# A change to a kernel

A Trainium2 kernel in Tile. Each change is traced through the code before it is run; then its result is given, and at the end why.

## The inputs

From the reference program:

~~~python
D_MODEL = 1024
BATCH = 1
SEQ = 2048
DEPTH = 1
HEAD_DIM = 64
N_HEADS_GROUP = 4
GROUP_WIDTH = N_HEADS_GROUP * HEAD_DIM
N_MIXERS = 4
D_MIX = N_MIXERS * GROUP_WIDTH
D_PLE = 256
RWKV_DECAY_RANK = 32
RWKV_ICL_RANK = 32
RWKV_GATE_RANK = 64
RWKV_GN_EPS = 64e-5
RWKV_WIDTHS = (GROUP_WIDTH, GROUP_WIDTH, GROUP_WIDTH, RWKV_DECAY_RANK, RWKV_ICL_RANK, RWKV_GATE_RANK)
D_IN_A = 3 * GROUP_WIDTH + RWKV_DECAY_RANK + RWKV_ICL_RANK + RWKV_GATE_RANK
GLA_KEY_DIM = 32
GLA_QK_WIDTH = N_HEADS_GROUP * GLA_KEY_DIM
GLA_GATE_RANK = 16
GLA_TAU = 16.0
GLA_CHUNK = 64
GLA_WIDTHS = (GLA_QK_WIDTH, GLA_QK_WIDTH, GROUP_WIDTH, GLA_GATE_RANK, GROUP_WIDTH)
D_IN_B = 2 * GLA_QK_WIDTH + 2 * GROUP_WIDTH + GLA_GATE_RANK
MLSTM_CONV = 4
MLSTM_CHUNK = 64
MLSTM_WIDTHS = (GROUP_WIDTH, GROUP_WIDTH, GROUP_WIDTH, GROUP_WIDTH, N_HEADS_GROUP, N_HEADS_GROUP)
D_IN_C = 4 * GROUP_WIDTH + 2 * N_HEADS_GROUP
MLA_Q_RANK = 256
MLA_KV_RANK = 128
MLA_NOPE = 64
MLA_ROPE = 32
TOP_K = 2
~~~

The reference program's inputs, by name, type and shape:

~~~text
x: float32 [1, 2048, 1024]
p: float32 [1, 1, 2048, 256]
positions: int32 [1, 2048]
w_in: float32 [1, 1024, 3128]
rwkv_mu: float32 [1, 896]
rwkv_w0: float32 [1, 256]
rwkv_w_up: float32 [1, 32, 256]
rwkv_a0: float32 [1, 256]
rwkv_a_up: float32 [1, 32, 256]
rwkv_g_up: float32 [1, 64, 256]
rwkv_k_k: float32 [1, 256]
rwkv_k_a: float32 [1, 256]
rwkv_r_k: float32 [1, 4, 64]
rwkv_gn_g: float32 [1, 256]
rwkv_gn_b: float32 [1, 256]
gla_alpha_up: float32 [1, 16, 128]
gla_alpha_b: float32 [1, 128]
gla_norm_g: float32 [1, 256]
mlstm_conv_w: float32 [1, 4, 512]
mlstm_conv_b: float32 [1, 512]
mlstm_i_b: float32 [1, 4]
mlstm_f_b: float32 [1, 4]
mlstm_norm_g: float32 [1, 256]
mla_q_norm_g: float32 [1, 256]
mla_w_uq: float32 [1, 256, 384]
mla_kv_norm_g: float32 [1, 128]
mla_w_ukv: float32 [1, 128, 512]
w_out: float32 [1, 1024, 1024]
ln1_g: float32 [1, 1024]
ln1_b: float32 [1, 1024]
moe_w_rg: float32 [1, 1024, 4]
moe_b_rg: float32 [1, 4]
moe_w_re: float32 [1, 1024, 32]
moe_b_re: float32 [1, 32]
moe_w_gate: float32 [1, 32, 1024, 512]
moe_w_up: float32 [1, 32, 1024, 512]
moe_w_down: float32 [1, 32, 512, 1024]
ple_w_gate: float32 [1, 1024, 1024]
ple_b_gate: float32 [1, 1024]
ple_w: float32 [1, 256, 1024]
ln2_g: float32 [1, 1024]
ln2_b: float32 [1, 1024]
~~~

## The kernel

This version passes the check below. Parts that the changes do not touch are left out, as marked.

~~~python
import itertools
import types
from contextlib import ExitStack
import concourse.bass as bass
import concourse.tile as tile
from concourse import mybir
F32 = mybir.dt.float32
F32R = mybir.dt.float32r
BF = mybir.dt.bfloat16
I32 = mybir.dt.int32
U32 = mybir.dt.uint32
AF = mybir.ActivationFunctionType
OP = mybir.AluOpType
# ... lines 14 to 16 left out
S = 2048
D = 1024
# ... lines 19 to 23 left out
class Layer:
    def __init__(self, ctx, tc, I):
        self.ctx, self.tc, self.nc, self.I = ctx, tc, tc.nc, I
        self.consts = ctx.enter_context(tc.tile_pool(name="consts", bufs=1))
        self.dram = ctx.enter_context(tc.tile_pool(name="scratch", bufs=1, space=DRAM))
        self.sm = ctx.enter_context(tc.tile_pool(name="small", bufs=2))
# ... lines 30 to 32 left out
        self.ident = self.consts.tile([128, 128], F32, name="ident")
        nc.gpsimd.tensor_scalar(self.ident, self.jmp, 0.0, None, op0=OP.is_equal)
    def pool(self, ctx, name, bufs=1, **kw):
        return ctx.enter_context(self.tc.tile_pool(name=name, bufs=bufs, reuse_waits="tile", **kw))
    QL = None
    def split(self, src, hi, lo, scale=None, eng=None):
        nc = self.nc
        if scale is None:
            nc.scalar.copy(hi, src)
            (eng and nc.gpsimd or nc.vector).tensor_sub(lo, src, hi.bitcast(F32))
        else:
            nc.scalar.activation(hi, src, AF.Copy, scale=scale)
            nc.vector.scalar_tensor_tensor(lo, src, scale, hi.bitcast(F32), op0=OP.mult, op1=OP.subtract)
    def mm3(self, out, lh, ll, rh, rl, start, stop):
        nc = self.nc
        nc.tensor.matmul(out, lh, rh, start=start, stop=False)
        nc.tensor.matmul(out, lh, rl, start=False, stop=False)
        nc.tensor.matmul(out, ll, rh, start=False, stop=stop)
    def rsqrt(self, v, y, n, tag):
        nc = self.nc
        t = self.sm.tile([128, n], F32, name="rs_t" + tag)
        ti = t.bitcast(I32)
        p = v.shape[0]
        nc.vector.tensor_scalar(ti[:p], v.bitcast(I32), 1, None, op0=OP.logical_shift_right)
        nc.vector.tensor_scalar(y.bitcast(I32), ti[:p], -1.0, float(0x5F3759DF), op0=OP.mult, op1=OP.add)
        for _ in range(3):
            nc.vector.tensor_mul(t[:p], y, y)
            nc.vector.scalar_tensor_tensor(t[:p], t[:p], -0.5, v, op0=OP.mult, op1=OP.mult)
            nc.vector.scalar_tensor_tensor(y, t[:p], 1.5, y, op0=OP.add, op1=OP.mult)
    FM = {"r0": (0, 128), "r1": (128, 128), "k0": (256, 128), "k1": (384, 128),
          "v0": (512, 128), "v1": (640, 128), "lora": (768, 128), "gq": (896, 128),
          "gk": (1024, 128), "mq0": (1680, 128), "mq1": (1808, 128), "mk0": (1936, 128),
          "mk1": (2064, 128), "cq0": (2712, 128), "cq1": (2840, 128), "ckv": (2968, 128)}
    SHIFT = {"r0": 0, "r1": 1, "k0": 2, "k1": 3, "v0": 4, "v1": 5, "lora": 6}
    TM = {"gv": 1152, "gg": 1424, "mv": 2192, "mo": 2448}
    RWKV_BLOCKS = [("f", "lora", "r0"), ("f", "r1", "k0"), ("f", "k1", "v0"), ("f", "v1", "misc")]
    GM_BLOCKS = [("f", "gq", "gk"), ("t", "gv"), ("t", "gg"), ("f", "mq0", "mq1"), ("f", "mk0", "mk1"), ("t", "mv"), ("t", "mo")]
    MLA_BLOCKS = [("f", "cq0", "cq1"), ("f", "ckv", None)]
    def proj_scratch(self):
        self.u = {}
        for h in range(2):
            for n in list(self.FM) + ["misc"]:
                self.u[n, h] = self.dram.tile([128 if n != "misc" else 64, HALF], F32, name=f"u_{n}_{h}")
            for n in self.TM:
                self.u[n, h] = self.dram.tile([HALF, 256], F32, name=f"u_{n}_{h}")
# ... lines 78 to 82 left out
    def proj(self, h, blocks):
# ... lines 84 to 86 left out
        banks = itertools.cycle((pbank,) if h else (pbank, self.abank, self.bbank))
# ... lines 88 to 91 left out
        for q in range(2):
            xh = self.xp.tile([128, 8, 512], F32R, name="xh")
            xl = self.xp.tile([128, 8, 512], F32R, name="xl")
            for tt in range(4):
                t0 = h * HALF + q * 512 + tt * 128
                for k0 in range(0, 8, 4):
                    xt = next(raws)()
                    nc.sync.dma_start(out=xt, in_=x[t0:t0 + 128, k0 * 128:k0 * 128 + 512])
                    p = next(banks)()
                    for k in range(4):
                        nc.tensor.transpose(p[:, k * 128:(k + 1) * 128], xt[:, k * 128:(k + 1) * 128], self.ident)
                    d = slice(tt * 128, (tt + 1) * 128)
                    self.split(p.rearrange("p (k t) -> p k t", k=4), xh[:, k0:k0 + 4, d], xl[:, k0:k0 + 4, d])
# ... lines 105 to 108 left out
        for blk in blocks:
# ... lines 110 to 115 left out
            else:
                cols = [(m * 128, self.FM[n][0], 128) for m, n in enumerate(blk[1:]) if n]
# ... lines 118 to 120 left out
            for k in range(0, 8, 2):
# ... lines 122 to 127 left out
                self.split(raw[:, :, :ncol], wh[:, k:k + 2, :ncol], wl[:, k:k + 2, :ncol])
            if blk[0] == "f":
                for m, n in enumerate(blk[1:]):
# ... lines 131 to 133 left out
                    for q in range(2):
# ... lines 135 to 143 left out
                        elif i is None:
                            nc.scalar.copy(us, p)
                        else:
                            mu = self.mu[:, i:i + 1]
                            nc.scalar.activation(us, p, AF.Copy, scale=self.nmu[:, i:i + 1])
# ... lines 149 to 154 left out
            else:
                n = blk[1]
                for q in range(2):
                    for t2 in range(2):
# ... lines 159 to 168 left out
                        if n in ("gg", "mo"):
                            nc.scalar.activation(us, p, AF.Tanh, scale=0.5)
                        else:
                            nc.scalar.copy(us, p)
# ... lines 173 to 178 left out
    def conv(self, i, p, y, more):
        nc = self.nc
        nc.scalar.activation(y, p, AF.Identity, scale=self.cw[:, i, 3:4], bias=self.cb[:, i:i + 1])
# ... lines 182 to 189 left out
    def bcast_row(self, pool, ap, n, name, scale=None):
        t = pool.tile([128, n], F32, name=name)
        self.nc.sync.dma_start(out=t, in_=dap(ap, 0, [[0, 128], [1, n]]))
        if scale is not None:
            self.nc.vector.tensor_scalar(t, t, scale, None, op0=OP.mult)
# ... lines 195 to 199 left out
    def mixer_consts(self, ctx):
# ... lines 201 to 215 left out
        nc.vector.tensor_copy(self.identb, self.ident)
# ... lines 217 to 239 left out
    def sigmoid(self, out, in_, bias=0.0):
        self.nc.scalar.activation(out, in_, AF.Tanh, bias=bias, scale=0.5)
        self.nc.gpsimd.tensor_scalar(out, out, 0.5, 0.5, op0=OP.mult, op1=OP.add)
    def head_norm(self, yt, nt, eps, center, gain, tag):
# ... lines 244 to 246 left out
        st = self.sm.tile([128, 2, n], F32, name="hn_st" + tag, bufs=1)
# ... lines 248 to 255 left out
        rs = self.sm.tile([128, n], F32, name="hn_rs" + tag, bufs=1)
# ... lines 257 to 384 left out
        nc.scalar.activation(ep, d, AF.Exp, scale=-self.KAP)
        nc.scalar.activation(em, d, AF.Exp, scale=self.KAP)
        RA = e.tile([128, 2, 2, 256], F32, name="ra2")
        BK = e.tile([128, 2, 2, 256], F32, name="bk2")
        for _ in range(self.NORM_LAG):
# ... lines 390 to 458 left out
    def rwkv_a(self, q, tt):
# ... lines 460 to 465 left out
        R = e.tile([128, 4, 128], F32, name="R")
# ... lines 467 to 475 left out
        AM = []
# ... lines 477 to 490 left out
    def rwkv_b(self, q, tt):
        nc, e = self.nc, self.re
        RA, BK, v, f, bon, lo, dtq = self.rw[q]
        R, bk, AM = self.rw.pop((q, tt))
# ... lines 495 to 545 left out
        for cc in range(2):
# ... lines 547 to 550 left out
            if not first:
                x = self.xs[ch % 2]
                src = self.xend if ch == 0 else self.rprev
# ... lines 554 to 644 left out
        nc.scalar.activation(t, t, AF.Exp, scale=-1.0)
        nc.scalar.activation(t, t, AF.Ln, bias=1.0)
# ... lines 647 to 655 left out
        nc.scalar.activation(z, p, AF.Identity, bias=self.alb)
# ... lines 657 to 677 left out
        nc.scalar.activation(ep, la, AF.Exp, scale=1.0 / 16)
        nc.scalar.activation(la, la, AF.Exp, scale=-1.0 / 16)
# ... lines 680 to 700 left out
    def gla(self, q):
# ... lines 702 to 705 left out
        for tt in range(4):
# ... lines 707 to 714 left out
            st = e.tile([128, 4, 128], F32, name="g_am")
# ... lines 716 to 818 left out
    def mlstm_gates(self):
        nc = self.nc
        with ExitStack() as ctx:
# ... lines 822 to 834 left out
            G = w.tile([64, 4, 128], F32, name="mg_G")
# ... lines 836 to 972 left out
    def rope_tables(self):
        nc, sm, e = self.nc, self.sm, self.re
# ... lines 975 to 1008 left out
    def mla_consts(self):
# ... lines 1010 to 1013 left out
        src = I["mla_w_uq"][0].rearrange("(a p) (h c) -> a p h c", p=128, c=96)
# ... lines 1015 to 1024 left out
        src = I["mla_w_ukv"][0].rearrange("p (h b c) -> b p h c", b=2, c=64)
# ... lines 1026 to 1050 left out
    def mla_norms(self, q):
# ... lines 1052 to 1068 left out
        rs = self.sm.tile([128, 2, 4], F32, name="mla_rs")
# ... lines 1070 to 1072 left out
    def mla_latents(self, q, cn, rs):
# ... lines 1074 to 1119 left out
        for t2 in range(2):
# ... lines 1121 to 1126 left out
            nc.scalar.copy(self.v1[:, t0:t0 + 2], p.rearrange("p (t h c) -> p t h c", t=2, h=4))
    def mla_keys(self, hd, q):
# ... lines 1129 to 1132 left out
        self.split(x[0:64], self.kh[hd % 2][0:64, r], self.kl[hd % 2][0:64, r])
    def mla_query(self, hd, q):
# ... lines 1135 to 1142 left out
        self.split(x[0:96], qh[0:96], ql, eng=self.QL)
        self.qs[hd, q] = (qh, ql)
        yield
        nm = self.sm.tile([128, 4], F32, name="mla_nm")
        for tt in range(4):
            t = q * 4 + tt
            m4 = self.sm.tile([128, 4], F32, name="mla_m4")
            nb = t // 4 + 1
            for b in range(nb):
# ... lines 1152 to 1158 left out
                nc.vector.tensor_reduce(m4[:, b:b + 1], p[:, 0:n], axis=AX.X, op=OP.max)
                yield
            nc.vector.tensor_reduce(nm[:, tt:tt + 1], m4[:, 0:nb], axis=AX.X, op=OP.max, negate=True)
        p = self.mbank()
        for tt in range(4):
            nc.tensor.matmul(p[96:97, tt * 128:tt * 128 + 128], nm[:, tt:tt + 1], self.ident, start=True, stop=True)
        nc.scalar.copy(qh[96:97], p[96:97])
        yield
    PTS, SUMS, LAG = 6, (3,), 1
    def mla_pv(self, po, hd, nk, pair):
        for k, c, x in (pair.pop(0), pair.pop(0)):
            self.nc.tensor.matmul(po[k % 2 * 64:k % 2 * 64 + 64, c * 128:512], self.v1[:, k, hd, :], x, start=k < 2,
                                  stop=k >= nk - 2, skip_group_check=True)
    def mla_attend(self, hd, q):
        nc, l = self.nc, self.l
        qh, ql = self.qs.pop((hd, q))
# ... lines 1175 to 1181 left out
        for kt in range(nk):
# ... lines 1183 to 1186 left out
            for i, (a, b) in enumerate(((kh, qh), (kh[0:96], ql), (kl, qh[0:96]))):
# ... lines 1188 to 1205 left out
        nc.scalar.copy(ot, po)
# ... lines 1207 to 1211 left out
        rc = self.sm.tile([128, 4], F32, name="mla_rc")
# ... lines 1213 to 1219 left out
    def mla(self):
# ... lines 1221 to 1223 left out
        for q in range(4):
            if q + self.NORMS < 4:
                ready.append(self.mla_norms(q + self.NORMS))
            self.mla_latents(q, *ready.pop(0))
# ... lines 1228 to 1232 left out
        def lead():
            for i, (hd, q) in enumerate(blocks):
                while keys and keys[0][0] == hd:
                    self.mla_keys(*keys.pop(0))
                for _ in self.mla_query(hd, q):
# ... lines 1238 to 1242 left out
        for i, (hd, q) in enumerate(blocks):
            while at <= i:
                at = next(ahead, 99)
            for _ in self.mla_attend(hd, q):
                work += self.LEAD
                if keys and keys[0][0] <= hd + 1:
                    self.mla_keys(*keys.pop(0))
# ... lines 1250 to 1257 left out
    def late_pools(self, ctx):
        self.rc = self.pool(ctx, "rc")
        self.wgu = self.pool(ctx, "m_gu", 8)
        self.hl = self.pool(ctx, "hl", 2)
        self.psb = self.pool(ctx, "ps_b", 2, space=PSUM)
        self.mark = {}
    def g_tile(self):
        return self.wgu.tile([128, 2, D], F32R, name="m_g")
    def weights(self, parts, n, scale=None, pool=None):
# ... lines 1267 to 1270 left out
        h, l = ((pool or self.wt).tile([128, 1060], F32R, name="wt") for _ in range(2))
        self.split(raw[:, 0:n], h[:, 0:n], l[:, 0:n], scale)
        return h, l
    def transpose_split(self, src, hi, lo, spread=False):
        nc = self.nc
        n = src.shape[-1] // 128
        for k0 in range(0, n, 4):
            m = min(4, n - k0)
            p = self.psb.tile([128, 512], F32, name="bank")
            for k in range(m):
                nc.tensor.transpose(p[:, k * 128:k * 128 + 128], src[:, (k0 + k) * 128:(k0 + k + 1) * 128], self.ident)
            h, l = hi[:, k0:k0 + m], lo[:, k0:k0 + m]
            if spread:
                h, l = (x.rearrange("p k (s g) -> p k g s", g=2) for x in (h, l))
                self.split(p[:, 0:m * 128].rearrange("p (k g s) -> p k g s", k=m, g=2), h, l)
            else:
                self.split(p[:, 0:m * 128].rearrange("p (k t) -> p k t", k=m), h, l)
    def turned(self, src, pool=None, spread=False):
        x = (pool or self.hl).tile([128, 8, 2, 128], F32R, name="xhl")
        self.transpose_split(src, x[:, :, 0], x[:, :, 1], spread)
        return x[:, :, 0], x[:, :, 1], x
    def layer_norm(self, z, g, b):
        nc = self.nc
        st = self.sm.tile([128, 2, 6], F32, name="ln_st")
        for i in range(2):
            nc.vector.bn_stats(st[:, i], z[:, i * 512:i * 512 + 512])
        mv = self.sm.tile([128, 2], F32, name="ln_mv")
        nc.vector.bn_aggr(mv, st.rearrange("p a b -> p (a b)"))
        v = self.sm.tile([128, 1], F32, name="ln_v")
        nc.vector.tensor_scalar(v, mv[:, 1:2], 1e-5, None, op0=OP.add)
        rs = self.sm.tile([128, 1], F32, name="ln_rs")
        self.rsqrt(v, rs, 1, "l")
        nc.vector.tensor_scalar(z, z, mv[:, 0:1], rs, op0=OP.subtract, op1=OP.mult)
        nc.vector.tensor_mul(z, z, g)
        nc.gpsimd.tensor_add(z, z, b)
    def out_weights(self):
        self.wo, self.pg = [], []
        for k in range(8):
            self.wo.append(self.weights([(0, D, self.I["w_out"][0][k * 128:k * 128 + 128])], D))
            yield
    def out_proj(self):
        nc, I = self.nc, self.I
        self.x1d = self.dram.tile([S + 128, D], F32, name="x1d")
        self.accd = self.dram.tile([S, D], F32, name="accd")
        self.x1 = []
        with ExitStack() as ctx:
# ... lines 1317 to 1320 left out
            g = self.bcast_row(c, I["ln1_g"], D, "ln1_g")
            b = self.bcast_row(c, I["ln1_b"], D, "ln1_b")
            for t in range(T):
                q, r = t // 4, slice((t % 4) * 128, (t % 4) * 128 + 128)
                y = self.wide.tile([128, 1060], F32, name="wide")[:, 0:D]
                for i, m in enumerate("abcd"):
                    nc.sync.dma_start(out=y[:, i * 256:i * 256 + 256], in_=self.yd[m, q][r])
                x = w.tile([128, D], F32, name="o_x")
                nc.sync.dma_start(out=x, in_=I["x"][0, t * 128:t * 128 + 128])
                yh, yl, _ = self.turned(y)
# ... lines 1331 to 1336 left out
                if t % 2 == 0:
                    pair = self.g_tile()
                    self.x1 += [pair[:, i].bitcast(F32) for i in range(2)]
                x1 = self.x1[t]
                nc.vector.scalar_tensor_tensor(x1, x, self.ALPHA, p.rearrange("p a b -> p (a b)"), op0=OP.mult, op1=OP.add)
                self.layer_norm(x1, g, b)
                nc.sync.dma_start(out=self.x1d[t * 128:t * 128 + 128], in_=x1)
                if t in self.PLE_AT:
                    self.ple_weight()
            z = self.wide.tile([128, 1060], F32, name="wide")[:, 0:D]
# ... lines 1347 to 1377 left out
    def pick(self, vals, mx, io, n, k, name):
# ... lines 1379 to 1384 left out
        nc.vector.tensor_reduce(ix, eq, axis=AX.X, op=OP.min)
# ... lines 1386 to 1388 left out
    def route(self, t0, n, lg):
        nc, w = self.nc, self.rw_
        tl = lambda name, *s: w.tile([128] + list(s), F32, name=name)
        red = lambda o, i, op: nc.vector.tensor_reduce(o, i, axis=AX.X, op=op)
# ... lines 1393 to 1423 left out
        for k, ix in enumerate((i1, i2)):
# ... lines 1425 to 1431 left out
    def route_place(self, r):
# ... lines 1433 to 1435 left out
        red = lambda o, i, op: nc.vector.tensor_reduce(o, i, axis=AX.X, op=op)
        p = self.psb.tile([128, 512], F32, name="bank")
# ... lines 1438 to 1454 left out
        for k in range(2):
            for i in range(n):
                st = nc.gpsimd.indirect_dma_start(out=self.listd[:, :], out_offset=bass.IndirectOffsetOnAxis(ap=ix[:, k, i:i + 1], axis=0),
# ... lines 1458 to 1462 left out
    def ple_weight(self):
        k = len(self.pg)
        r = slice(k * 128, k * 128 + 128)
        I = self.I
        self.pg.append(self.weights([(0, 4, I["moe_w_rg"][0, r]), (4, 32, I["moe_w_re"][0, r]), (36, 1024, I["ple_w_gate"][0, r])], 1060,
                                    pool=self.wt2 if k < 2 else None))
    def ple(self):
        nc, I = self.nc, self.I
        with ExitStack() as ctx:
# ... lines 1472 to 1477 left out
            bias = c.tile([128, 1060], F32, name="pbias")
            for o, n, a in ((0, 4, "moe_b_rg"), (4, 32, "moe_b_re"), (36, 1024, "ple_b_gate")):
                nc.sync.dma_start(out=bias[:, o:o + n], in_=dap(I[a], 0, [[0, 128], [1, n]]))
            X, GT, LG, G0 = {}, {}, {}, []
# ... lines 1482 to 1485 left out
            def gates(t, groups):
                xh, xl, _ = X[t]
# ... lines 1488 to 1492 left out
                pp = [ps.tile([128, 512], F32, name="gate3") for _ in cols]
# ... lines 1494 to 1527 left out
            def logits(t):
                xh, xl, _ = X.pop(t)
# ... lines 1530 to 1574 left out
            lt = self.wide.tile([128, 1060], F32, name="wide")
# ... lines 1576 to 1589 left out
    def lists(self, lt):
# ... lines 1591 to 1593 left out
        lt = lt[0:n, 0:768].rearrange("q (i s c) -> q i s c", i=3, c=2)
        nc.sync.dma_start(out=lt[:, 0].rearrange("q s c -> q (s c)"),
                          in_=dap(self.listd, 0, [[self.SLOTS * 2, 32], [256, self.NB], [1, 256]]))
        p = self.psb.tile([128, 512], F32, name="bank")
        for j, (i, k) in enumerate(((0, 0), (0, 1), (1, 1), (2, 0))):
# ... lines 1599 to 1602 left out
            nc.tensor.transpose(p[:, j * 128:j * 128 + n], lt[:, i, :, k], self.ident[0:n, 0:n])
# ... lines 1604 to 1625 left out
        self.cnt = c.tile([1, 32], I32, name="m_cnt")
        nc.vector.tensor_copy(self.cnt, self.base[0:1])
# ... lines 1628 to 1631 left out
        self.turn_cnt, self.turn_max = (c.tile([1, 36], I32, name="m_t" + n) for n in ("cnt", "max"))
        nc.vector.tensor_copy(self.turn_cnt, t[:, 0, 1:37])
        nc.vector.tensor_copy(self.turn_max, t[:, 1, 0:36])
    def moe_pools(self, ctx):
        self.ps = self.pool(ctx, "ps_m", space=PSUM)
        self.wraw = self.pool(ctx, "m_raw", 5)
        self.wdn = self.pool(ctx, "m_dn", 2)
        self.mw = self.pool(ctx, "m_w", 2)
    ORDER = [i % 4 * 8 + i // 4 for i in range(32)]
    def raw_gu(self, e, k):
        I, e = self.I, self.ORDER[e]
        raw = self.wraw.tile([128, 2, 1024], F32, name="m_raw")
        for i, a in enumerate(("moe_w_gate", "moe_w_up")):
            src = I[a][0].rearrange("e d f -> (e d) f")[e * 1024 + k * 256:e * 1024 + k * 256 + 256]
            self.mark["sp"] = self.nc.sync.dma_start(out=raw[:, :, i * 512:i * 512 + 512], in_=src.rearrange("(a p) f -> p a f", p=128))
        return raw
    def raw_dn(self, e, k):
        e = self.ORDER[e]
        raw = self.wraw.tile([128, 2, 1024], F32, name="m_raw")
        src = self.I["moe_w_down"][0].rearrange("e f d -> (e f) d")[e * 512 + k * 256:e * 512 + k * 256 + 256]
        self.nc.sync.dma_start(out=raw, in_=src.rearrange("(a p) f -> p a f", p=128))
        return raw
    def d_tiles(self):
        return [self.wdn.tile([128, 2, 1024], F32R, name="m_d" + n) for n in "hl"]
    def split_piece(self, hl, raw, lo_eng):
        h, l = hl
        for i in range(2):
            self.nc.scalar.copy(h[:, i], raw[:, i])
            lo_eng.tensor_sub(l[:, i], raw[:, i], h[:, i].bitcast(F32))
        return h, l
# ... lines 1662 to 1664 left out
    def moe_banks(self):
        one = lambda name, *n: self.ps.tile([128] + list(n) + [512], F32, name=name, bufs=1)
        self.gu = [one(f"m_g{b}", 2) for b in range(2)]
        self.yb = one("m_y", 2)
        for t in self.gu + [self.yb]:
# ... lines 1670 to 1679 left out
    def lean(self, x, W, p, n, full):
        for j in range(2):
            c = slice(j * 512, j * 512 + 512)
            for k in range(n):
                wh, wl = W[k // 2]
                for i, w in enumerate((wh, wl)):
                    self.nc.tensor.matmul(p[:, j], x[0][:, k], w[:, k % 2, c], start=k == 0 and i == 0, stop=k == n - 1 and i == 1)
        with self.tc.If(full):
# ... lines 1688 to 1690 left out
    def moe_gu(self, x, W, banks, piece=None, half=False):
        for k in range(8) if piece is None else (2 * piece, 2 * piece + 1):
            wh, wl = W[k // 2] if piece is None else W
            ps = self.passes(x, wh, wl, k, half)
            for i, (a, b) in enumerate(ps):
                for j in range(2):
                    self.mark["pe"] = self.nc.tensor.matmul(banks[:, j], a, b[:, k % 2, j * 512:j * 512 + 512],
                                          start=k == 0 and i == 0, stop=k == 7 and i == len(ps) - 1)
    def fold(self, p, m):
        t = self.mw.tile([128, 512], F32, name="m_fold", bufs=1)
        for j in range(2):
            h = t[64 * j:64 * j + 64]
            self.nc.scalar.activation(h, p[64:128, j], AF.Identity, scale=m[64:128])
            self.nc.vector.tensor_add(p[0:64, j], p[0:64, j], h)
    def moe_h(self, banks, gate, t=None):
        nc = self.nc
        if t is None:
            t = self.mw.tile([128, 512], F32, name="m_t", bufs=3)
        self.mark["act"] = nc.scalar.activation(t, banks[:, 0], AF.Tanh, scale=0.5)
        self.mark["dve"] = nc.vector.scalar_tensor_tensor(t, t, 1.0, banks[:, 0], op0=OP.add, op1=OP.mult)
        nc.vector.scalar_tensor_tensor(t, t, gate, banks[:, 1], op0=OP.mult, op1=OP.mult)
        return t
    def moe_ht(self, t, spread=False):
        h = self.mw.tile([128, 4, 2, 128], F32R, name="m_h", bufs=3)
        self.transpose_split(t, h[:, :, 0], h[:, :, 1], spread)
        return h[:, :, 0], h[:, :, 1], h
    def moe_dn(self, h, W, p, piece=None, half=False):
        for j in range(2):
            for k in range(4) if piece is None else (2 * piece, 2 * piece + 1):
                wh, wl = W[k // 2] if piece is None else W
                ps = self.passes(h, wh, wl, k, half)
                for i, (a, b) in enumerate(ps):
                    self.nc.tensor.matmul(p[:, j], a, b[:, k % 2, j * 512:j * 512 + 512],
                                          start=k == 0 and i == 0, stop=k == 3 and i == len(ps) - 1)
    def moe_y(self, p, m=None):
        y = self.mw.tile([128, D], F32, name="m_y", bufs=3)
        v = y.rearrange("p (j d) -> p j d", j=2)
        for j in range(2):
            self.nc.scalar.copy(v[:, j], p[:, j])
# ... lines 1730 to 1732 left out
    def moe_put(self, y, idx):
        self.mark["pool"] = self.nc.gpsimd.indirect_dma_start(out=self.accd[:, :], out_offset=bass.IndirectOffsetOnAxis(ap=idx, axis=0),
                                                              in_=y, in_offset=None, bounds_check=S - 1, oob_is_err=False,
                                                              compute_op=OP.add)
    def moe(self, G0=(), x0=None, experts=32):
# ... lines 1738 to 1753 left out
                                          reason="keeps few registers live")
            return v
        self.mark = {}
        hx = self.mw.tile([128, 512], F32, name="m_hx", bufs=1)
        nc.gpsimd.memset(hx, 0.0)
        GW, DW, H, Y, cnt = {}, {}, {}, {}, {}
        self.moe_banks()
        X = self.X = [self.mw.tile([128, D], F32, name=f"m_xg{b}", bufs=1) for b in range(3)]
        for t in X:
            nc.gpsimd.memset(t, 0.0)
        def load_g(e):
            done = list(G0) if e == 0 else []
            R = [self.raw_gu(e, k) for k in range(len(done), 4)]
            GW[e] = done + [self.split_piece((self.g_tile(), self.g_tile()), r, nc.gpsimd if i == len(R) - 1 else nc.vector) for i, r in enumerate(R)]
        def load_d(e):
            R = [self.raw_dn(e, k) for k in range(2)]
            DW[e] = [self.split_piece(self.d_tiles(), r, g) for r, g in zip(R, (nc.vector, nc.gpsimd))]
        def gather0(e):
            if e < experts:
                self.moe_gather(idx(e, 0), X[0])
        def gather(e):
            if e < experts:
                with tc.If(cnt[e, "pool"] > 128):
                    self.moe_gather(idx(e, 1), X[1])
                    with tc.If(cnt[e, "pool"] > 256):
                        self.moe_gather(idx(e, 2), X[2])
        def put1(e):
            with tc.If(cnt[e, "pool"] > 128):
                self.moe_put(Y.pop(e), put(e, 1))
        def turn(e, b):
            return self.moe_ht(H.pop((e, b)), spread=b > 0)
        def sized(e, b, f):
            with tc.If(cnt[e, "pe"] > 128 * b + 64) as c:
# ... lines 1787 to 1790 left out
        def down0(e, h):
            self.moe_dn(h, DW[e], yb)
            self.moe_put(self.moe_y(yb), put(e, 0))
        def down1(e, h):
            with tc.If(cnt[e, "pe"] > 128):
                sized(e, 1, lambda s: self.moe_dn(h, DW[e], yb, half=s))
            Y[e] = self.moe_y(yb, half(e, 1))
        def third(e):
            with tc.If(cnt[e + 1, "four"] > 256):
                if e >= 0:
                    with tc.If(one(e) > 256):
                        h = self.moe_ht(hx)
                        self.beside_lo(h, half(e, 2))
                        self.lean(h, DW[e], yb, 4, cnt[e, "pe"] > 320)
                        self.moe_put(self.moe_y(yb, half(e, 2)), put(e, 2))
                if e + 1 < experts:
                    with tc.If(one(e + 1) > 256):
                        x = self.turned(X[2])
                        self.beside_lo(x, half(e + 1, 2))
                        self.lean(x, GW[e + 1], yb, 8, cnt[e + 1, "pe"] > 320)
# ... lines 1811 to 1815 left out
        def counts(e):
            if e % 4 == 0:
                for t, k, g in ((self.turn_cnt, "pe", [ET.PE]), (self.turn_cnt, "pool", [ET.Pool]), (self.turn_max, "four", FOUR)):
                    for i, v in enumerate(load_counts(t, e, g)):
                        cnt[e + i, k] = v
# ... lines 1821 to 1825 left out
        x0 = x0 or self.turned(X[0])
        x1 = self.turned(X[1], spread=True)
        b0, b1 = self.gu
        ht = None
        for e in range(experts):
# ... lines 1831 to 1836 left out
            self.moe_gu(x0, GW[e], b0)
            with tc.If(cnt[e, "pe"] > 128):
                sized(e, 1, lambda s: self.moe_gu(x1, GW[e], b1, half=s))
            H[e, 0] = self.moe_h(b0, gate(e, 0))
            self.fold(b1, half(e, 1))
            H[e, 1] = self.moe_h(b1, gate(e, 1))
            if e + 1 < experts:
                x0 = self.turned(X[0])
                load_g(e + 1)
            if e == 31:
                self.lx, self.lp, self.lt = {}, {}, {}
                self.late_x(T - self.LATE)
            if e:
                down0(e - 1, ht[0])
            h0 = turn(e, 0)
            if e:
                down1(e - 1, ht[1])
            ht = h0, turn(e, 1)
            if e + 1 < experts:
                x1 = self.turned(X[1], spread=True)
            load_d(e)
        e, t = experts - 1, T - self.LATE
        if e == 31:
            self.late_turn(t)
            self.late_gate_loads()
            self.late_gate(t)
        third(e)
        down0(e, ht[0])
        put1(e - 1)
        down1(e, ht[1])
        put1(e)
        if e == 31:
            self.late_turn(t + 1)
            self.late_embed_loads()
    def moe_general(self):
        nc, tc, I = self.nc, self.tc, self.I
        self.mark = {}
        c = self.mw
        top = c.tile([1, 1], I32, name="q_top", bufs=1)
        topf = c.tile([1, 32], F32, name="q_topf", bufs=1)
        nc.vector.tensor_copy(topf, self.cnt)
        nc.vector.tensor_reduce(topf[:, 0:1], topf, axis=AX.X, op=OP.max)
# ... lines 1879 to 1881 left out
        with tc.If(flag > first):
            with tc.For_i(0, 32, 1) as e:
                n = nc.values_load(self.cnt[0:1, bass.ds(e, 1)], min_val=0, max_val=S)
                with tc.If(n > first):
                    with tc.For_i(first, S, 128) as b:
                        with tc.If(n > b):
                            lt = c.tile([128, 2], F32, name="q_lt")
                            nc.sync.dma_start(out=lt, in_=self.listd[bass.ds(e * self.SLOTS + b, 128), :])
                            idx, gate = (c.tile([128, 1], t, name=f"q_{i}") for i, t in enumerate((I32, F32)))
                            self.slots(lt[:, 0:1], lt[:, 1:2], idx, gate)
                            x = self.raw_tile()[:, 0]
                            self.moe_gather(idx, x)
                            x = self.turned(x)
                            def piece(src, n, k):
                                raw = self.raw_tile()
                                for r in range(2):
                                    o = k * 256 + r * 128
                                    for i, a in enumerate(src):
                                        w = D // len(src)
                                        nc.sync.dma_start(out=raw[:, r, i * w:i * w + w], in_=I[a][0].rearrange("e r c -> (e r) c")[bass.ds(e * n + o, 128), :])
                                hl = [self.wraw.tile([128, 2, D], F32R, name="m_raw") for _ in range(2)]
                                return self.split_piece(hl, raw, nc.vector)
                            for k in range(4):
                                self.moe_gu(x, piece(("moe_w_gate", "moe_w_up"), 1024, k), self.gu[0], k)
                            h = self.moe_ht(self.moe_h(self.gu[0], gate))
# ... lines 1907 to 1909 left out
    def raw_tile(self):
        return self.wraw.tile([128, 2, D], F32, name="m_raw")
    def pairs(self, ap, i):
        return ap[i * 256:i * 256 + 256].rearrange("(t p) d -> p t d", p=128)
    def late_x(self, t):
        x = self.raw_tile() if t == T - self.LATE else self.wdn.tile([128, 2, D], F32, name="m_dh")
        self.nc.sync.dma_start(out=x, in_=self.pairs(self.x1d, t // 2))
        self.lx[t], self.lx[t + 1] = x[:, 0], x[:, 1]
    def late_turn(self, t):
        self.lx[t] = self.turned(self.lx[t])
    def late_gate_loads(self):
        self.lg = []
        self.ln2 = self.X
        for t, n in zip(self.ln2, ("ln2_g", "ln2_b", "ple_b_gate")):
            self.nc.sync.dma_start(out=t, in_=dap(self.I[n], 0, [[0, 128], [1, D]]))
        for i in range(4):
            raw = self.raw_tile()
            self.nc.sync.dma_start(out=raw, in_=self.pairs(self.I["ple_w_gate"][0], i))
            for k in range(2):
                g = self.g_tile()
                self.split(raw[:, k], g[:, 0], g[:, 1])
                self.lg.append(g)
    def late_embed_loads(self):
        raw = self.raw_tile()
        self.nc.sync.dma_start(out=raw, in_=self.pairs(self.I["ple_w"][0], 0))
        h, l = self.d_tiles()
        for k in range(2):
            self.split(raw[:, k], h[:, k], l[:, k], 0.5)
        self.le = h, l
    def late_p(self, t):
        pt = self.mw.tile([128, 512], F32, name="m_t", bufs=3)[:, 0:256]
        self.nc.sync.dma_start(out=pt, in_=self.I["p"][0, 0, t * 128:t * 128 + 128])
        h = self.mw.tile([128, 4, 2, 128], F32R, name="m_h", bufs=3)
        ph, pl = h[:, 0:2, 0], h[:, 0:2, 1]
        self.transpose_split(pt, ph, pl)
        self.lp[t] = ph, pl
    def late_gate(self, t):
        nc = self.nc
        xh, xl, _ = self.lx.pop(t)
        banks = [self.gu[t % 2][:, j] for j in range(2)]
        for k in range(8):
            w = self.lg[k]
            for i, (a, b) in enumerate(((xh, 0), (xh, 1), (xl, 0))):
                for j, p in enumerate(banks):
                    nc.tensor.matmul(p, a[:, k], w[:, b, j * 512:j * 512 + 512], start=k == 0 and i == 0, stop=k == 7 and i == 2)
        gt = self.mw.tile([128, D], F32, name="m_y", bufs=3)
        for j, p in enumerate(banks):
            g = slice(j * 512, j * 512 + 512)
            nc.vector.tensor_add(gt[:, g], p, self.ln2[2][:, g])
        nc.scalar.activation(gt, gt, AF.Tanh, scale=0.5)
        self.lt[t] = gt
    def late_embed(self, t):
        ph, pl = self.lp.pop(t)
        eh, el = self.le
        for k in range(2):
            for i, (a, b) in enumerate(((ph, eh), (ph, el), (pl, eh))):
                for j in range(2):
                    self.nc.tensor.matmul(self.yb[:, j], a[:, k], b[:, k, j * 512:j * 512 + 512],
                                          start=k == 0 and i == 0, stop=k == 1 and i == 2)
        gt = self.lt[t]
        self.nc.vector.scalar_tensor_tensor(gt, gt, 1.0, self.yb.rearrange("p a b -> p (a b)"), op0=OP.add, op1=OP.mult)
    def finish(self, out):
        nc = self.nc
        t = T - self.LATE
        self.late_p(t)
        self.late_p(t + 1)
        self.late_x(t + 2)
        self.norm2(out, 0)
        self.late_turn(t + 2)
        self.late_gate(t + 1)
        self.late_embed(t)
        self.late_p(t + 2)
        self.norm2(out, 1)
        self.late_turn(t + 3)
        self.norm2(out, 2)
        self.late_gate(t + 2)
        self.late_embed(t + 1)
        self.late_p(t + 3)
        self.late_gate(t + 3)
        self.norm2(out, 3)
        self.late_embed(t + 2)
        self.late_embed(t + 3)
        self.norm2(out, t // 2)
        self.norm2(out, 4)
        self.norm2(out, 5)
        self.norm2(out, t // 2 + 1)
    def norm2(self, out, p):
        nc, G = self.nc, 2
        g, b, _ = self.ln2
        mv = self.sm.tile([128, G, 2], F32, name="f_mv")
        z = self.raw_tile() if p != 4 else self.wdn.tile([128, 2, D], F32, name="m_dl")
        nc.sync.dma_start(out=z, in_=self.pairs(self.accd, p))
        for i in range(G):
            t = p * G + i
            if t in self.lt:
                nc.gpsimd.tensor_add(z[:, i], z[:, i], self.lt.pop(t))
            if t in self.ACT_STATS:
                a = self.sm.tile([128, 4], F32, name="f_a")
                for f in range(2):
                    for j in range(2):
                        junk = self.mw.tile([128, 512], F32, name="m_t", bufs=3)
                        nc.scalar.activation(junk, z[:, i, j * 512:j * 512 + 512], (AF.Identity, AF.Square)[f], accum_out=a[:, 2 * f + j:2 * f + j + 1],
                                             **({"bias": m} if f else {}))
                    if f == 0:
                        m = self.sm.tile([128, 1], F32, name="f_m")
                        nc.vector.tensor_scalar(m, a[:, 0:1], a[:, 1:2], -1.0 / D, op0=OP.add, op1=OP.mult)
                nc.vector.tensor_scalar(mv[:, i, 0:1], m, -1.0, None, op0=OP.mult)
                nc.vector.tensor_scalar(mv[:, i, 1:2], a[:, 2:3], a[:, 3:4], 1.0 / D, op0=OP.add, op1=OP.mult)
                continue
            st = self.sm.tile([128, 2, 6], F32, name="ln_st")
            for j in range(2):
                nc.vector.bn_stats(st[:, j], z[:, i, j * 512:j * 512 + 512])
            nc.vector.bn_aggr(mv[:, i], st.rearrange("p a b -> p (a b)"))
        v, rs, sh = (self.sm.tile([128, G], F32, name="f_" + n) for n in ("v", "rs", "sh"))
        nc.vector.tensor_scalar(v, mv[:, :, 1], 1e-5, None, op0=OP.add)
        self.rsqrt(v, rs, G, "f")
        nc.vector.scalar_tensor_tensor(sh, mv[:, :, 0], -1.0, rs, op0=OP.mult, op1=OP.mult)
        for i in range(G):
            t, zi = p * G + i, z[:, i]
            if t in self.DVE_ENDS:
                nc.vector.scalar_tensor_tensor(zi, zi, mv[:, i, 0:1], g, op0=OP.subtract, op1=OP.mult)
                nc.vector.scalar_tensor_tensor(zi, zi, rs[:, i:i + 1], b, op0=OP.mult, op1=OP.add)
            else:
                nc.scalar.activation(zi, zi, AF.Identity, scale=rs[:, i:i + 1], bias=sh[:, i:i + 1])
                nc.vector.tensor_mul(zi, zi, g)
                nc.gpsimd.tensor_add(zi, zi, b)
            nc.sync.dma_start(out=out[t * 128:t * 128 + 128], in_=zi)
def layer(ctx, tc, I, out):
    L = Layer(ctx, tc, I)
    L.proj_scratch()
    L.mixer_scratch()
    with ExitStack() as c:
        mix, gm, mla, early, late, rw, pr = (c.enter_context(ExitStack()) for _ in range(7))
        L.mixer_consts(mix)
        L.rwkv_pools(rw)
        r = L.rwkv()
        L.proj_pools(pr)
        rates = [itertools.cycle(x) for x in L.RATES]
        def step():
            for _ in range(next(rates[L.second_half])):
# ... lines 2050 to 2060 left out
        for blk in L.proj(1, L.RWKV_BLOCKS + L.MLA_BLOCKS + L.GM_BLOCKS):
# ... lines 2062 to 2067 left out
            if n == L.LAST_AT:
                for _ in r:
# ... lines 2070 to 2098 left out
        for x in (g, m):
            for _ in x:
# ... lines 2101 to 2106 left out
        for _ in d:
            next(w, None)
        for _ in w:
# ... lines 2110 to 2129 left out
def kernel(**inputs):
# ... lines 2131 to 2135 left out
    for name in _INS:
        a = np.ascontiguousarray(inputs[name])
        arrays[f"in_{name}"] = a
        I[name] = nc.dram_tensor(f"in_{name}", a.shape, mybir.dt.from_np(a.dtype), kind="ExternalInput").ap()
    out = nc.dram_tensor("out", (1, S, D), F32, kind="ExternalOutput").ap()
# ... lines 2141 to 2144 left out
~~~

## The check

Each version is built for the chip and then run in the instruction-level simulator with its race detector on. The run must end, and the outputs must be finite and agree with the reference within bounds. A version can fail by a data race, a semaphore race, a deadlock, NaN or inf, wrong values, a read of memory that it has not written, or a refusal by the build. The simulator fills memory that was never written with NaN and refuses most reads of bytes that still belong to an earlier tile. Tile gives a tile its slot at its first write; tiles of one tag take their slots in the order in which the code first writes them, while other ready work may be reordered; a deadlock over slots is found when the kernel is built.

## Change 1, to the kernel above

~~~diff
--- before.py
+++ after.py
@@ -1289,6 +1289,17 @@
         x = (pool or self.hl).tile([128, 8, 2, 128], F32R, name="xhl")
         self.transpose_split(src, x[:, :, 0], x[:, :, 1], spread)
         return x[:, :, 0], x[:, :, 1], x
+    def turned_if(self, src, cond):
+        nc = self.nc
+        x = self.hl.tile([128, 8, 2, 128], F32R, name="xhl")
+        banks = [self.psb.tile([128, 512], F32, name="bank") for _ in range(2)]
+        with self.tc.If(cond):
+            for k in range(8):
+                nc.tensor.transpose(banks[k // 4][:, k % 4 * 128:k % 4 * 128 + 128], src[:, k * 128:k * 128 + 128], self.ident)
+        for i, p in enumerate(banks):
+            h, l = (x[:, 4 * i:4 * i + 4, a].rearrange("p k (s g) -> p k g s", g=2) for a in range(2))
+            self.split(p.rearrange("p (k g s) -> p k g s", k=4, g=2), h, l)
+        return x[:, :, 0], x[:, :, 1], x
     def layer_norm(self, z, g, b):
         nc = self.nc
         st = self.sm.tile([128, 2, 6], F32, name="ln_st")
@@ -1853,7 +1864,7 @@
                 down1(e - 1, ht[1])
             ht = h0, turn(e, 1)
             if e + 1 < experts:
-                x1 = self.turned(X[1], spread=True)
+                x1 = self.turned_if(X[1], cnt[e + 1, "pe"] > 128)
             load_d(e)
         e, t = experts - 1, T - self.LATE
         if e == 31:
~~~

### Trace

1. The diff, hunk by hunk.
   - Hunk 1 adds `turned_if(self, src, cond)`. It takes one `xhl` tile from `self.hl` (2 buffers) and two PSUM tiles tagged `bank` from `self.psb` (2 buffers, one 2 KiB bank each). It puts eight 128x128 transposes inside `tc.If(cond)` and leaves the two splits outside that block.
   - Hunk 2 replaces the in-loop `x1 = self.turned(X[1], spread=True)` with `self.turned_if(X[1], cnt[e + 1, "pe"] > 128)`. The pre-loop `x1` keeps the old form.

2. Shapes and layout on the taken path. The old path, with `src.shape[-1] // 128 = 8`, runs k0 = 0 and 4, m = 4, and for each group fills one bank and splits it. The new path has `banks[k // 4]` at columns `k % 4 * 128`: k = 0..3 fill bank 0 columns 0..511, and k = 4..7 fill bank 1. The old destination is `hi[:, k0:k0 + m]` with `hi = x[:, :, 0]`, rearranged `"p k (s g) -> p k g s"`. The new one is `x[:, 4 * i:4 * i + 4, a]` for a = 0, 1, with the same rearrangement. The source rearrange `"p (k g s) -> p k g s"`, k=4, g=2 is also the same. With the condition true, the bytes in `x` are those of the old code. No operand becomes illegal: the transposes write PSUM, ScalarE copies from PSUM, and VectorE subtracts with one PSUM input and one SBUF input.

3. Does `cnt[e + 1, "pe"]` exist at that point? `counts(e)` runs a body at `e % 4 == 0` and fills `cnt[e + i, k]` for "pe", "pool" and "four" together. The lines that call it are left out. X[1] must hold expert e + 1's rows before this transpose, and `gather` tests `cnt[e, "pool"] > 128` for its own argument, so the gather for e + 1 needs the "pool" entry in that iteration or earlier. The "pe" entry is stored by the same call. The largest index is 31. The key suspicion closes on `for t, k, g in (...)`.

4. Can the engine evaluate the condition? The "pe" value is loaded with `[ET.PE]`. The only instructions in the new block are `nc.tensor.transpose`, on TensorE. `tc.If(cnt[e, "pe"] > 128)` around `moe_gu` has the same engine content, so the register is on the engine that branches.

5. Can the slots deadlock? `psb` has 2 buffers and the new helper holds two banks at once. The tiles before it, from `turn(e, 1)` through `transpose_split`, are released after their splits, which depend on nothing later. Both new banks are first written by transposes in the If, k = 0 then k = 4, and then read by the two splits. The transposes need X[1] and the ident only. No instruction inside the If waits for a third bank, so no cycle appears.

6. What happens on the path not taken? The transposes are the only writers of `banks[0]` and `banks[1]`:
   `nc.tensor.transpose(banks[k // 4][:, k % 4 * 128:k % 4 * 128 + 128], ...)`.
   With the condition false none runs. Still, outside the block, `self.split(p.rearrange(...), h, l)` runs for both banks: `nc.scalar.copy(hi, src)` reads all 512 columns on 128 partitions, and `tensor_sub(lo, src, ...)` reads them again. The bytes in those two slots were last written as other `bank` tiles, those of `turn(e, 0)` and `turn(e, 1)`, whose `moe_ht` transposes take one bank each.

7. Is a neighbour covering this? `moe_banks` takes `m_g0`, `m_g1` and `m_y` with `bufs=1`, once before the loop, and goes over them in `for t in self.gu + [self.yb]:`, whose body is left out. Those are single persistent tiles, so `self.fold(b1, ...)` and `moe_h(b1, ...)` after a skipped `moe_gu` read bytes of the same tile, from an earlier trip or from whatever that loop put there. X[1] likewise is one persistent tile, memset to 0.0. The `bank` tiles in `turned_if` are new on each call and get no memset, so that protection does not extend to them.

8. Is the false path reached? There are 2048 tokens and TOP_K = 2, which makes 4096 assignments over 32 experts, an average of 128. For the condition to be true on all of e + 1 = 1..31, those 31 experts would need at least 31 * 129 = 3999 of the 4096, leaving at most 97 for expert 0. With any ordinary spread, several experts have 128 or fewer. Trips by hand: at e = 0 the test is on expert position 1, at e = 15 on position 16, at e = 30 on position 31. Each is close to an even chance, so the first skipped write is likely within the first few trips.

9. Would the skipped value matter numerically? `x1` is used in `moe_gu(x1, GW[e], b1, half=s)` under `tc.If(cnt[e, "pe"] > 128)`, the same count for the next e. On the false path the split's result is therefore never multiplied. Stale PSUM contents would be finite activations, and the output would not move. This removes F and E as the first symptom. The read itself remains: the check refuses most reads of bytes that still belong to an earlier tile, and it does not ask whether the result is used.

10. Ordering and collisions. The splits read banks that Tile tracks, with the transposes as declared writers and the earlier tile's readers ahead of them. The Trainium skill's PSUM page says that two engines on one bank and quadrant at once collide; on the taken path the dependency of split on transpose, tracked across the If, keeps TensorE's writes apart from the split's reads here. `xhl` is written fully by both splits in either case, so its later readers inside `moe_gu` have bytes of that tile.

11. Weighing. Indexing, registers and slots close. The remaining fault is the unconditional read of two fresh PSUM tiles whose only write is conditional, met on the first trip with a next count of at most 128, which the totals make nearly certain. The forecast is a refused read of another tile's bytes in the ScalarE copy of `split`. The residual doubt is whether the simulator attributes the slot to the new tile although its write was skipped.

Verdict before the run: it reads memory that it has not written, or goes out of bounds (chance of passing: 10 in 100).

### Result

The version read memory that it had not written, or went out of bounds.

~~~text
RuntimeError: Attempt to read data for psum tensor bank_19434 (id: 1173) accessed memory that's potentially conflicting with
  - bank_19371 (line 1279, 
~~~

## Trying a fix

Step 6 found this fault: bank_19434 fits a `turned_if` bank whose transposes were skipped, and bank_19371, from line 1279 in `transpose_split`, is an earlier `bank` tile. The message is cut there. A repair must write both banks unconditionally; `cnt[..., "pe"]` cannot guard the splits' engines.

~~~diff
--- before.py
+++ after.py
@@ -1294,4 +1294,6 @@
         x = self.hl.tile([128, 8, 2, 128], F32R, name="xhl")
         banks = [self.psb.tile([128, 512], F32, name="bank") for _ in range(2)]
+        for p in banks:
+            nc.vector.memset(p, 0.0)
         with self.tc.If(cond):
             for k in range(8):
~~~

The memsets claim both slots and fill all 512 columns outside the If, so the splits read zeros when it is skipped and transposed rows when it is taken. The zero `x1` is never multiplied. The new risk is the VectorE write ahead of TensorE on the same banks, which Tile should order across the If. The two slots still suffice and PSUM does not grow. A hidden second fault at the If is the remaining doubt. Chance of passing: 88 in 100.

The patched version passed the check.

The run confirms that writing both banks before `with self.tc.If(cond):` ends the refusal; the patched version was not run on a chip. It removes the refused read and keeps the transposes conditional. By the printed lines nothing uses the zeros either, so the patch probably only quiets the check. It adds two VectorE memsets per call, made even when the transposes follow. "A repair must write both banks unconditionally" is too strong: reading them only under the same condition, on a count that ScalarE and VectorE also hold, should serve as well (not run).

## Why change 1 failed

The deciding rule is the check's: most reads of bytes still owned by an earlier tile are refused, even if the result is unused. Before the change `transpose_split` protected these lines: it transposes unconditionally into every bank before splitting.

A chip has no tile ownership. It would split finite stale words into `x1`, and the printed consumer, `moe_gu(x1, ...)`, is skipped under the same count. So the stale words themselves probably do no harm (not run; a few loop lines are left out).

The trace in hindsight. Step 6 decided it. The arithmetic in step 8 recounts: 31 * 129 = 3999, and 4096 - 3999 = 97. Its "close to an even chance" was a guess about the routing; the result shows that a false condition was met. Step 9's "never multiplied", which the forecast of the try repeats, rested on the loop lines left out before `self.moe_gu(x0, GW[e], b0)`, and step 3 on the unseen callers of `counts`. The failing result settles the doubt of step 11: the simulator does keep the slot with the earlier tile when the new tile's write is skipped. The patched version bears this out, since a write outside the If was enough for it to pass.

To carry over. When a tile's writes move under `tc.If`, check that every read of that tile sits under the same condition or one that implies it, or that the tile is already written on the untaken path too; most reads of a fresh pool tile on the untaken path, in a slot that an earlier tile used, are refused even if the result is unused.
